# A change to a kernel

A Trainium2 kernel in raw Bass for eight cores. Each change is traced through the code before it is run; then its result is given, and at the end why.

## The inputs

From the reference program:

~~~python
D_MODEL = 1024
BATCH = 16
SEQ = 256
DEPTH = 2
DEC_BATCH = 2
DEC_SEQ = 4096
PAST_LEN = 512
GRID_W = 64
N_ADA = 6
D_FF = 4 * D_MODEL
EPS = 1e-6
NEG_INF = -1e30
Q_BLOCK = 128
ROPE_THETA = 10000.0
POOL_WIDTH = D_MODEL // 2
POOL_WINDOWS = (2, 4, 8, 16)
N_POOL_GROUPS = len(POOL_WINDOWS)
POOL_GROUP = POOL_WIDTH // N_POOL_GROUPS
MLA_HEADS = 8
MLA_NOPE = 64
MLA_ROPE = 32
MLA_QK = MLA_NOPE + MLA_ROPE
MLA_V = 64
Q_LORA = 256
KV_LORA = 128
SPLIT0 = (POOL_WIDTH, POOL_WIDTH + Q_LORA, POOL_WIDTH + Q_LORA + KV_LORA)
IN0_WIDTH = POOL_WIDTH + Q_LORA + KV_LORA + MLA_ROPE
OUT0_WIDTH = POOL_WIDTH + MLA_HEADS * MLA_V
NA_HEADS = 16
NA_HEAD_DIM = D_MODEL // NA_HEADS
NA_KH = 8
NA_KW = 16
def setup_inputs(seed: int = 0) -> dict:
    key = jax.random.key(seed)
    keys = jax.random.split(key, 48)
    counter = [0]
    def nk():
        counter[0] += 1
        return keys[counter[0] - 1]
    def nrm(shape, s=1.0):
        return s * jax.random.normal(nk(), shape, jnp.float32)
    def dense(shape, fan_in, s=1.0):
        return nrm(shape, s * fan_in ** -0.5)
    def gain(shape):
        return 1.0 + nrm(shape, 0.05)
    return {
        "x_prompt": nrm((BATCH, SEQ, D_MODEL)),
        "x_sample": nrm((DEC_BATCH, DEC_SEQ, D_MODEL)),
        "cache_l0_mla_ckv": nrm((DEC_BATCH, PAST_LEN, KV_LORA)),
        "cache_l0_mla_krope": nrm((DEC_BATCH, PAST_LEN, MLA_ROPE)),
        "cache_l1_na_k": nrm((DEC_BATCH, PAST_LEN, NA_HEADS, NA_HEAD_DIM)),
        "cache_l1_na_v": nrm((DEC_BATCH, PAST_LEN, NA_HEADS, NA_HEAD_DIM)),
        "c": nrm((DEC_BATCH, D_MODEL)),
        "c_ctx": nrm((D_MODEL,)),
        "w_ada_l0": dense((D_MODEL, N_ADA * D_MODEL), D_MODEL, 0.5),
        "b_ada_l0": nrm((N_ADA * D_MODEL,), 0.02),
        "norm_mix_l0": gain((D_MODEL,)),
        "norm_mlp_l0": gain((D_MODEL,)),
        "w_mlp1_l0": dense((D_MODEL, D_FF), D_MODEL),
        "w_mlp2_l0": dense((D_FF, D_MODEL), D_FF),
        "w_in_l0": dense((D_MODEL, IN0_WIDTH), D_MODEL),
        "q_lora_norm_l0": gain((Q_LORA,)),
        "kv_lora_norm_l0": gain((KV_LORA,)),
        "w_q_up_l0": dense((Q_LORA, MLA_HEADS * MLA_QK), Q_LORA),
        "w_kv_up_l0": dense((KV_LORA, MLA_HEADS * (MLA_NOPE + MLA_V)), KV_LORA),
        "mla_q_norm_l0": gain((MLA_QK,)),
        "mla_k_norm_l0": gain((MLA_QK,)),
        "w_pool_l0": dense((N_POOL_GROUPS, POOL_GROUP, POOL_GROUP), POOL_GROUP),
        "pool_scale_l0": gain((POOL_WIDTH,)),
        "w_out_l0": dense((OUT0_WIDTH, D_MODEL), OUT0_WIDTH),
        "w_ada_l1": dense((D_MODEL, N_ADA * D_MODEL), D_MODEL, 0.5),
        "b_ada_l1": nrm((N_ADA * D_MODEL,), 0.02),
        "norm_mix_l1": gain((D_MODEL,)),
        "norm_mlp_l1": gain((D_MODEL,)),
        "w_mlp1_l1": dense((D_MODEL, D_FF), D_MODEL),
        "w_mlp2_l1": dense((D_FF, D_MODEL), D_FF),
        "w_in_l1": dense((D_MODEL, 3 * D_MODEL), D_MODEL),
        "na_q_norm_l1": gain((NA_HEAD_DIM,)),
        "na_k_norm_l1": gain((NA_HEAD_DIM,)),
        "rel_bias_l1": nrm((NA_HEADS, 2 * NA_KH - 1, 2 * NA_KW - 1), 0.2),
        "w_out_l1": dense((D_MODEL, D_MODEL), D_MODEL),
    }
~~~

## The kernel

This version passes the check below. Parts that the changes do not touch are left out, as marked.

~~~python
import numpy as np
from contextlib import ExitStack
import concourse.bass as bass
import concourse.mybir as mybir
from concourse.bass_utils import run_bass_kernel_spmd
F32 = mybir.dt.float32
BF16 = mybir.dt.bfloat16
AF = mybir.ActivationFunctionType
ALU = mybir.AluOpType
AXX = mybir.AxisListType.X
D = 1024
EPS = 1e-6
# ... lines 13 to 23 left out
        self.sem, self.marks, self.known, self.step = sem, marks, known, step
# ... lines 25 to 29 left out
    def at(self, *key):
        return self.marks[key] if self.known else self.step
# ... lines 32 to 45 left out
def na_chunks():
    out = []
    for m in range(12):
        ra, rb = na_rows(2 * m), na_rows(2 * m + 1)
        out.append((m, min(ra[0], rb[0]) if rb else ra[0], max(ra[1], rb[1]) if rb else ra[1]))
# ... lines 51 to 55 left out
A_ADD, G_ADD = (0, 1, 3, 4, 6, 7), (2, 5)
N_ORDER, N_SLOT = (2, 0, 1, 3, 4, 5, 6, 7), (0, 1, 2, 0, 1, 2, 0, 1)
def a_add(name):
    if name[0] == "c":
        return tuple(range(8))
    return N_ORDER if name == "p" else A_ADD
# ... lines 62 to 69 left out
def pool_parts(b):
# ... lines 71 to 73 left out
    for wt in range(4 * (b - 1) - 1, min(4 * b, 11) + 1):
        out.append((16 if wt < 0 else 4 + wt, {2: 3, 9: 4}.get(wt, 0), (wt - 4 * (b - 1)) * 128))
    return out
def band_cut(g, b, kind, first):
    half = WINS[g] // 2
    lo, hi = first - (half - 1), first + 128 + half
    if b == 0:
        s = first // 256 * 256
# ... lines 82 to 87 left out
def tasks(g):
    h, u = unit(g)
    out = []
    j, r = divmod(u, 6)
    if h == 0 and j < 8:
        kb = KBO[j + 2]
        if r == 0:
            out.append(("K", 0, kb))
        elif r < 5:
            out.append(("V", kb * 4 + r - 1))
        elif j % 2 == 1:
            out.append(("Q", 1, j // 2))
    if h and h < 7 and u in (10, 22, 34, 46):
        out.append(("Q", h + 1, (u - 10) // 12))
    if h % 2 == 1 and h < 7 and r == 2 and 1 <= j <= 8:
        out.append(("K", h // 2 + 1, KBO[j - 1]))
# ... lines 104 to 113 stand in the diff
def ada_piece(n):
    n += 4
    return n // 12, n % 12
PRO = [("Q", 0, 1), ("K", 0, 0), ("Q", 0, 2), ("K", 0, 1), ("Q", 0, 3)] + [("V", t) for t in range(8)] + [("Q", 0, 0)]
PRO_BANK = (7, 0, 6, 1, 2)
PREP = list(PRO)
for g_ in range(8 * UNITS):
    PREP += [t for t in tasks(g_) if t[0] != "A" or t[2] == 0]
PREP_AT = {(k[:2] if k[0] in "AT" else k): i for i, k in enumerate(PREP)}
def prep_bank(key):
    i = PREP_AT[key]
    return PRO_BANK[i % 5] if i < len(PRO) else 7
def prep_before(key):
    i = PREP_AT[key]
    if i < len(PRO):
        return PREP[i - 5] if i >= 5 else None
# ... lines 130 to 132 left out
def emit(book, known):
    nc = bass.Bass("TRN2", target_bir_lowering=False)
    def din(name, shape):
        return nc.dram_tensor(name, list(shape), F32, kind="ExternalInput").ap()
    def dout(name, shape):
        return nc.dram_tensor(name, list(shape), F32, kind="ExternalOutput").ap()
# ... lines 139 to 177 left out
    with ExitStack() as st:
        psum = st.enter_context(nc.psum_tensor("psum", [128, 4096], F32))
# ... lines 180 to 272 left out
        ntmp[0].append(put("tmp_m3", 512))
        top[0] = X0
        KTL.append([put("KTL%d" % (2 + i), NTOK, BF16) for i in range(2)])
        QTL.append([put("QTL%d" % (2 + i), 1536, BF16) for i in range(2)])
        PL, E32 = [put("PL%d" % i, 1024, BF16) for i in range(4)], [put("E%d" % i, 1024) for i in range(2)]
        T1 = [put("T%d" % i, 1024) for i in range(2)]
# ... lines 279 to 281 left out
        ag_f.append([put("act1_%d" % i, 4 * 1536, BF16) for i in range(2)])
        mtmp.append([put("relu1_%d" % i, 512) for i in range(2)])
        assert top[0] <= R0
        top[0] = R4
        mh_f.append(put("h_mlp1", 8 * 1536, BF16))
        nsq.append(put("sq_m1", 4096, BF16))
        ntmp.append([put("tmp_m1%d" % i, 512) for i in range(3)])
        nrs.append([put("rs_m1%d" % i, 512) for i in range(2)])
# ... lines 290 to 314 left out
        xr_in, out_mm, out_ev = [sig("xr_in%d" % i, 16) for i in range(4)], sig("out_mm"), sig("out_ev")
        m1, relu, asq, m2, m2_ev = sig("m1"), sig("relu"), sig("asq"), sig("m2"), sig("m2_ev")
# ... lines 317 to 322 left out
        ev1, d_ln, d_rc, nr1, l_o, l_oe = sig("ev1"), sig("d_ln"), sig("d_rc"), sig("nr1"), sig("l_o"), sig("l_oe")
        y_st = sig("y_st", 16)
        segs = {0: [(tb * 512, NB[tb], cond_of(tb)) for tb in range(4)], 1: [(0, 512, 0), (512, 512, 1), (1024, 512, 1)]}
        def mlp_bufs(layer):
            ns = len(segs[layer])
# ... lines 328 to 330 left out
            return ns, hv, ag
# ... lines 332 to 335 left out
        for layer in range(2):
# ... lines 337 to 339 left out
            ns, hv, _ = mlp_bufs(layer)
            for si, (c0, n, cd) in enumerate(segs[layer]):
                NORMS["m%d.%d" % (layer, si)] = (XT[layer][:, :, c0:c0 + n], hv[:, :, si * 512:si * 512 + n], n, layer, 4, 3, cd, nsq[layer], ntmp[layer], nrs[layer],
# ... lines 343 to 371 left out
        def z_use(key, bank):
            ZUSE.append((key, bank))
        for i, name in enumerate(BLK):
            if name in KB_OF:
                EUSE.append(("k", i))
                RS2.append(("k", i))
            if i < 4:
                EUSE.append(("q", i))
                RS2.append(("q", i))
# ... lines 381 to 390 left out
            if kstat_at(i) is not None:
                STAT += [("k", kstat_at(i), a) for a in range(4)]
                EUSE.append(("r", kstat_at(i)))
                for a in range(4):
                    z_use(("k", kstat_at(i), a), 4 + a % 2)
            if 1 <= i <= 4:
                for t in range(4 * i - 4, 4 * i):
                    for half in range(2):
                        z_use(("qs", t, half), 6 - t % 2 * 2 + half)
                    STAT.append(("q", t))
            if i in (6, 7):
                EUSE.append(("tr", "q" if i == 6 else 0))
        EUSE.append(("r", 9))
# ... lines 404 to 414 left out
        W_ORDER = [w % g for g in range(8) for w in ("m1.0.%d", "m2.0.%d")]
        W_ORDER += ["qk.0", "v.0", "qk.1", "v.1", "qk.2", "v.2", "qk.3", "v.3", "wo.0", "wo.1"]
        W_ORDER += [w % g for g in range(8) for w in ("m1.1.%d", "m2.1.%d")]
# ... lines 418 to 481 left out
        def tasks1(g):
            c, s = divmod(g, 22)
            out = []
            if c and s < 3:
                out.append((("st", "ln", "ev")[s], c) + KQ1[6])
# ... lines 487 to 489 left out
            if r == 0:
                if j >= 2:
                    out.append(("ev", c + 1) + KQ1[j - 2])
                if j:
                    out.append(("sq", c + 1) + KQ1[j - 1])
                if c < 6 and 1 <= j <= 4:
                    out.append(("ve", c // 2 + 1, (c % 2) * 4 + j - 1))
            if r == 1 and j:
                out.append(("st", c + 1) + KQ1[j - 1])
            if r < 2 and j < 7:
                out.append(("kq", c + 1) + KQ1[j] + (r,))
            if r == 2:
                if j:
                    out.append(("ln", c + 1) + KQ1[j - 1])
                if c < 6 and j < 4:
                    out.append(("va", c // 2 + 1, (c % 2) * 4 + j))
# ... lines 506 to 508 left out
        for g_ in range(176):
            for t_ in tasks1(g_):
                if t_[0] == "st":
                    B7.append(t_)
                elif t_[0] == "va":
                    B7.append(("v",) + t_[1:])
# ... lines 515 to 572 left out
        def tensor(eng):
            def mm(out, lhsT, rhs, start, stop):
                return eng.matmul(out, lhsT=lhsT, rhs=rhs, start=start, stop=stop)
            def norm(name):
                n, sqb, bank = NORMS[name][2], NORMS[name][7], NORMS[name][10]
                sqv = sqb[:, 0:8 * n].rearrange("p (c t) -> p c t", c=8)
                i = N_AT[name]
                if i and NORMS[N_LIST[i - 1]][10] == bank:
                    eng.wait_ge(n_ln.sem, n_ln.at(N_LIST[i - 1]))
                for c in range(8):
                    if c in A_SQ:
                        eng.wait_ge(n_sqa.sem, n_sqa.at(name, c))
                    else:
                        eng.wait_ge(n_sqg.sem, n_sqg.at(name, c))
                    t = mm(PB[bank][:, 0:n], ones_b, sqv[:, c, :], c == 0, c == 7)
                t.then_inc(n_ss.sem, n_ss.up(name))
# ... lines 589 to 703 left out
            def pool(g):
# ... lines 705 to 714 left out
                for b in range(4):
# ... lines 716 to 718 left out
                    for n, (tile, kind, first) in enumerate(parts):
                        k0, k1, c0, c1 = band_cut(g, b, kind, first)
# ... lines 721 to 739 left out
            def ada_mms(m, lo, hi):
                layer, pc = m // 12, m % 12
                bank = PB[7] if m >= 4 else PB[4 + m % 2]
                if lo == 0:
                    eng.wait_ge(w_in[ada_slot(m)].sem, w_in[ada_slot(m)].at("ada", m))
                for kc in range(lo, hi):
                    t = mm(bank[0:2, :], csb[:, kc, :], ada_w[ada_slot(m)][:, kc, :], kc == 0, kc == 7)
                if hi == 8:
                    t.then_inc(ada_mm.sem, ada_mm.up(m))
# ... lines 749 to 754 left out
            def prep_free(key):
# ... lines 756 to 777 left out
                elif p[0] == "A":
                    eng.wait_ge(ada_row.sem, ada_row.at(p[1] + 4))
                elif p[0] == "T":
# ... lines 781 to 783 left out
            def prep(task):
                kind = task[0]
                if kind == "K":
                    _, p, kb = task
                    prep_free(task)
                    t = mm(PB[prep_bank(task)], wkvup[:, p * 128:(p + 1) * 128], ckvn[:, blk(kb)], True, True)
                    t.then_inc(pk_mm.sem, pk_mm.up(p, kb))
                elif kind == "V":
                    t_ = task[1]
                    prep_free(task)
                    t = mm(PB[prep_bank(task)], ckvn[:, t_ * 128:(t_ + 1) * 128], wkvup[:, 512:1024], True, True)
                    t.then_inc(pv_mm.sem, pv_mm.up(t_))
                elif kind == "Q":
                    _, h, tb = task
                    prep_free(task)
                    for kc in range(2):
                        t = mm(PB[prep_bank(task)][:, 0:NB[tb]], wqup[:, kc, h * 128:(h + 1) * 128], qln[:, kc, own(tb)], kc == 0, kc == 1)
                    t.then_inc(pq_mm.sem, pq_mm.up(h, tb))
                elif kind == "A":
# ... lines 803 to 809 stand in the diff
                    h = task[1]
                    g = h * UNITS + UNITS - 1
                    prep_free(task)
                    for s in range(2):
                        for c in range(2):
                            t = mm(PB[7][:, s * 256:(s + 1) * 256], v_ones(h, 16 + 2 * s + c), PT[g % 3][:, (2 * s + c) * 256:(2 * s + c + 1) * 256],
                                   c == 0, c == 1)
                    t.then_inc(pv.sem, pv.up(g))
            def scores(g):
                h, u = unit(g)
                p, hh = divmod(h, 2)
                j = u // 6
                if u % 6 == 0:
                    eng.wait_ge(pk_ev.sem, pk_ev.at(p, KBO[j]))
                    eng.wait_ge(pk_ro.sem, pk_ro.at(p, KBO[j]))
                if u == 0:
# ... lines 826 to 841 left out
                    b = q0 // 512 - 1
                    if h and t_ == 0:
                        eng.wait_ge(raw_ev.sem, raw_ev.at(h - 1, b + 1))
                    if h == 0 and b in (0, 2):
                        if t_ == 8:
                            eng.wait_ge(a_one.sem, a_one.at())
                        if t_ < 8:
                            eng.wait_ge(pv_eva.sem, pv_eva.at(t_))
                        else:
                            eng.wait_ge(pv_evd.sem, pv_evd.at(t_))
                    t = mm(PB[b][:, 0:n], v_ones(h, t_), PT[g % 3][:, col:col + n], t_ == 0, t_ == 39)
                t.then_inc(pv.sem, pv.up(g))
            def mlp(layer):
                ns, hv, ag = mlp_bufs(layer)
                def up(g):
                    w1n = "m1.%d.%d" % (layer, g)
# ... lines 858 to 863 stand in the diff
                            i = (g * ns + si) * 4 + j
                            if i >= 4:
                                eng.wait_ge(relu.sem, relu.at(layer, i - 4))
                            n = segs[layer][si][1]
                            for c in range(8):
                                t = mm(PB[i % 4][:, 0:n], w1[:, c, j * 128:(j + 1) * 128], hv[:, c, si * 512:si * 512 + n], c == 0, c == 7)
                            t.then_inc(m1.sem, m1.up(layer, i))
                def down(g):
                    w2n = "m2.%d.%d" % (layer, g)
                    w2 = wview(w2n, 4, 1024)
                    eng.wait_ge(w_sig(w2n).sem, w_sig(w2n).at(w2n))
                    for si in range(ns):
                        eng.wait_ge(asq.sem, asq.at(layer, (g * ns + si) * 4 + 3))
                        n = segs[layer][si][1]
                        for m in range(8):
                            i = (g * ns + si) * 8 + m
                            if i >= 4:
                                eng.wait_ge(m2_ev.sem, m2_ev.at(layer, i - 4))
                            for j in range(4):
                                t = mm(PB[4 + i % 4][:, 0:n], w2[:, j, m * 128:(m + 1) * 128], ag[g % 2][:, j, si * 512:si * 512 + n], j == 0, j == 3)
                            t.then_inc(m2.sem, m2.up(layer, i))
                        if layer == 0 and g == 7 and si:
                            norm("c%d" % (si - 1))
# ... lines 887 to 894 left out
            for m in range(4):
                if m >= 2:
                    eng.wait_ge(ada_row.sem, ada_row.at(m - 2))
                ada_mms(m, 0, 8)
# ... lines 899 to 901 left out
                if m == 0:
                    norm("p")
            for i, name in enumerate(BLK):
                if i and i + 1 < len(BLK):
                    norm(BLK[i + 1])
# ... lines 907 to 910 left out
                if i == 0:
                    norm("w0")
# ... lines 913 to 952 left out
                for task in tasks(g):
                    prep(task)
            eng.wait_ge(wo_in.sem, wo_in.at(1))
            for tb in range(4):
                if tb == 0:
                    eng.wait_ge(mx_ev.sem, mx_ev.at(3, 3))
                eng.wait_ge(nrm.sem, nrm.at(7, tb))
                for m in range(8):
                    i = tb * 8 + m
                    if i >= 4:
                        eng.wait_ge(out_ev.sem, out_ev.at((i - 4) // 8, (i - 4) % 8))
                    for k in range(8):
                        rhs = po[:, k, own(tb)] if k < 4 else attn[:, k - 4, own(tb)]
                        t = mm(PB[3 + i % 4][:, 0:NB[tb]], wout[k // 4][:, k % 4, m * 128:(m + 1) * 128], rhs, k == 0, k == 7)
                    t.then_inc(out_mm.sem, out_mm.up(tb, m))
                if tb == 0:
# ... lines 969 to 975 stand in the diff
                i = KQ_AT[key]
                w = wview("qk.%d" % (c // 2), 8, 512)
                cols, n, _ = kq_cols(kind, j)
                col = (c % 2) * 256 + (128 if kind == "k" else 0)
                if lo == 0:
                    if kq_before(i):
                        eng.wait_ge(l_ev.sem, l_ev.at(*kq_before(i)))
                    if (kind, j) == ("k", 0):
                        wn = "qk.%d" % (c // 2)
                        eng.wait_ge(w_sig(wn).sem, w_sig(wn).at(wn))
                for kc in range(lo, hi):
                    t = mm(kq_bank(*key)[:, 0:n], w[:, kc, col:col + 128], hT1[:, kc, cols], kc == 0, kc == 7)
                if hi == 8:
                    t.then_inc(l_p.sem, l_p.up(*key))
            def kq_ones(c, kind, j):
                key = (c, kind, j)
# ... lines 992 to 1081 left out
            for tb in range(4):
# ... lines 1083 to 1085 left out
                if tb == 0:
                    norm("c3")
# ... lines 1088 to 1109 left out
                        kq_mm(*task[1:4], 4 * task[4], 4 * task[4] + 4)
                    elif task[0] == "va":
                        v_mm(task[1], task[2], 0)
                        v_mm(task[1], task[2], 1)
            values1(175)
            for n in range(2):
                eng.wait_ge(w_sig("wo.%d" % n).sem, w_sig("wo.%d" % n).at("wo.%d" % n))
            for qi in range(3):
                eng.wait_ge(nr1.sem, nr1.at(7, qi))
                for m in range(8):
                    i = qi * 8 + m
                    if i >= 4:
                        eng.wait_ge(l_oe.sem, l_oe.at((i - 4) // 8, (i - 4) % 8))
                    for k in range(8):
                        w = wview("wo.%d" % (k // 4), 4, 1024)
                        t = mm(PB[i % 4], w[:, k % 4, m * 128:(m + 1) * 128], attn1[:, k, blk(qi)], k == 0, k == 7)
# ... lines 1126 to 1132 stand in the diff
                return eng.scalar_tensor_tensor(out=out, in0=in0, scalar=scalar, in1=in1, op0=op0, op1=op1)
            def mul(out, a, b):
                return eng.tensor_tensor(out=out, in0=a, in1=b, op=ALU.mult)
            def norm(name, order=N_ORDER):
                x, _, n, layer, a, _, cd, _, tm, rss, _ = NORMS[name]
                eng.wait_ge(n_rs.sem, n_rs.at(name))
                for c in order:
                    p = tmp_before(name, c)
                    if p:
                        h_done(eng, *p)
                    t = stt(tm[N_SLOT[c]][:, 0:n], x[:, c, :], MOD(layer, a, cd)[:, c:c + 1],
                            rss[N_AT[name] % 2][:, 0:n], ALU.mult, ALU.mult)
                    t.then_inc(n_t.sem, n_t.up(name, c))
            def norm_c(name, c):
                x, _, n, layer, a, _, cd, _, tm, rss, _ = NORMS[name]
                eng.wait_ge(n_rs.sem, n_rs.at(name))
# ... lines 1149 to 1244 left out
            def prep(task):
# ... lines 1246 to 1263 left out
                elif kind == "Q":
                    _, h, tb = task
                    i, bank, q = Q_AT[task], PB[prep_bank(task)], QT[h % 2]
                    if h >= 2:
                        eng.wait_ge(s_mm.sem, s_mm.at((h - 1) * UNITS - 1))
                    eng.wait_ge(pq_mm.sem, pq_mm.at(h, tb))
                    eng.wait_ge(rq_in[i % 2].sem, rq_in[i % 2].at(i))
                    if tb == 0:
                        t = stt(q[0:96, blk(0)], bank[0:96, :], V_GQ[0:96, :], RQ[i % 2][0:96, :], ALU.mult, ALU.mult)
                        t.then_inc(pq_t.sem, pq_t.up(h, tb))
                        return
                    j, n = P_AT[task], NB[tb]
                    stt(q[0:64, own(tb)], bank[0:64, 0:n], V_GQ[0:64, :], RQ[i % 2][0:64, 0:n], ALU.mult, ALU.mult)
                    eng.wait_ge(rp_in[j % 2].sem, rp_in[j % 2].at(j))
                    if j:
                        eng.wait_ge(pq_ro.sem, pq_ro.at(*P_USE[j - 1][1:]))
# ... lines 1280 to 1286 stand in the diff
                    ada_sum(m)
                    if m % 12 == 11:
                        eng.wait_ge(ada_add.sem, ada_add.at(m))
                        if m // 12:
                            gains(1, 1, V_NMIX[1])
                        gains(m // 12, 4, V_NMLP[m // 12])
            def evacuate(h, qb):
                g = h * UNITS + (UNITS - 2 if qb else UNITS - 1)
                eng.wait_ge(pv.sem, pv.at(g))
                if h:
                    eng.wait_ge(nrm.sem, nrm.at(h - 1, qb))
                n = NB[qb]
                eng.tensor_copy(out=raw[qb][:, 0:n], in_=PB[qb - 1 if qb else 7][:, 0:n]).then_inc(raw_ev.sem, raw_ev.up(h, qb))
            def normalize(h, qb):
                v, o, n = slice(64 * (h % 2), 64 * (h % 2) + 64), slice(64 - 64 * (h % 2), 128 - 64 * (h % 2)), NB[qb]
                eng.wait_ge(raw_ev.sem, raw_ev.at(h, qb))
# ... lines 1303 to 1305 left out
                eng.reciprocal(out=rden[v, 0:n], in_=raw[qb][o, 0:n]).then_inc(rec.sem, rec.up(h, qb))
                eng.wait_ge(rec.sem, rec.at(h, qb))
                t = mul(attn[v, h // 2, own(qb)], raw[qb][v, 0:n], rden[v, 0:n])
                t.then_inc(nrm.sem, nrm.up(h, qb))
            def add_x(out, ps, layer, kind, cd, m):
                return stt(out, ps, MOD(layer, kind, cd)[:, m:m + 1], out, ALU.mult, ALU.add)
            def mlp(layer):
                ns, _, ag = mlp_bufs(layer)
                def up(g):
                    for si in range(ns):
                        if g >= 2:
                            eng.wait_ge(m2.sem, m2.at(layer, ((g - 2) * ns + si) * 8 + 7))
                        for j in range(4):
                            i = (g * ns + si) * 4 + j
                            eng.wait_ge(relu.sem, relu.at(layer, i))
                            n = segs[layer][si][1]
# ... lines 1322 to 1327 stand in the diff
                            i = (g * ns + si) * 8 + m
                            eng.wait_ge(m2.sem, m2.at(layer, i))
                            if g:
                                eng.wait_ge(m2_ev.sem, m2_ev.at(layer, i - 8 * ns))
                            t = add_x(XT[layer][:, m, c0:c0 + n], PB[4 + i % 4][:, 0:n], layer, 5, cd, m)
                            t.then_inc(m2_ev.sem, m2_ev.up(layer, i))
                            if layer == 0 and g == 7 and si >= 2 and m >= 4:
                                norm_c("c%d" % (si - 2), C_DVE[m - 4])
                up(0)
                for g in range(1, 8):
                    up(g)
                    down(g - 1)
                down(7)
            eng.wait_ge(c_pool.sem, c_pool.at("ident"))
            eng.tensor_copy(out=ident_b, in_=ident_f).then_inc(c_dve.sem, c_dve.up())
            for m in range(4):
# ... lines 1344 to 1351 left out
            norm("p")
            for i, name in enumerate(BLK):
                if i == 4:
                    norm("o0", N_ORDER[:5])
                    k_stat(2)
                    norm("o0", N_ORDER[5:])
                elif i + 1 < len(BLK):
                    norm(BLK[i + 1])
# ... lines 1360 to 1392 left out
                        evacuate(h - 1, qb)
                    evacuate(h - 1, 0)
                for task in tasks(g):
                    prep(task)
                if h and u in NRM_UNIT:
                    normalize(h - 1, NRM_UNIT[u])
            for qb in (1, 2, 3, 0):
                evacuate(7, qb)
            for qb in (0, 1, 2, 3):
                normalize(7, qb)
            eng.wait_ge(ada_add.sem, ada_add.at("g", 0, 4))
            for tb in range(4):
                eng.wait_ge(xr_in[tb].sem, xr_in[tb].at())
                for m in range(8):
                    eng.wait_ge(out_mm.sem, out_mm.at(tb, m))
                    t = add_x(xT[:, m, own(tb)], PB[3 + (tb * 8 + m) % 4][:, 0:NB[tb]], 0, 2, cond_of(tb), m)
# ... lines 1409 to 1415 stand in the diff
                    norm_c(name, c)
            def kq_evac(c, kind, j):
                key = (c, kind, j)
                i = KQ_AT[key]
                rs, bank = rs1[i % 3], kq_bank(*key)
                _, n, cols = kq_cols(kind, j)
                eng.wait_ge(l_rs.sem, l_rs.at(*key))
                if c >= 2 and (kind, j) == ("k", 0):
                    eng.wait_ge(s1.sem, s1.at((c - 1) * 22 - 1))
                if c == 1 and (kind, j) == ("k", 0):
                    eng.wait_ge(x_sp.sem, x_sp.at(3))
                if (kind, j) == ("k", 0):
                    if c:
                        eng.wait_ge(l_kst.sem, l_kst.at(c - 1))
                    stt(kf, bank, V_NGK, rs, ALU.mult, ALU.mult).then_inc(l_kf.sem, l_kf.up(c))
                g = V_NGK if kind == "k" else V_NGQ
# ... lines 1432 to 1491 left out
                    elif task[0] == "ve":
                        v_evac1(*task[1:])
                if kind == "l":
                    tabled(g)
                if g % 22 in (17, 20):
                    normalize1(c, 0 if g % 22 == 17 else 1)
                if g % 22 == 5 and c:
                    normalize1(c - 1, 2)
            evacuate1(7, 1, 2)
            normalize1(7, 2)
            for qi in range(3):
                eng.wait_ge(x_re[qi].sem, x_re[qi].at())
                for m in range(8):
                    eng.wait_ge(l_o.sem, l_o.at(qi, m))
                    t = add_x(xT1[:, m, blk(qi)], PB[(qi * 8 + m) % 4], 1, 2, 0 if qi == 0 else 1, m)
# ... lines 1507 to 1513 stand in the diff
                if bias is None:
                    return eng.activation(out=out, in_=in_, func=func, scale=scale)
                return eng.activation(out=out, in_=in_, func=func, bias=bias, scale=scale)
            def x_ready(name):
                if name in BLK:
                    i = BLK.index(name)
                    eng.wait_ge(x_in[i % 2].sem, x_in[i % 2].at(name))
                elif name[:2] == "m0":
                    eng.wait_ge(out_ev.sem, out_ev.at(int(name[3]), 7))
                elif name[0] == "c":
                    eng.wait_ge(m2_ev.sem, m2_ev.at(0, 231 + 8 * int(name[1])))
                elif name[:2] == "m1":
                    eng.wait_ge(l_oe.sem, l_oe.at(int(name[3]), 7))
            def norm_sq(name):
                x, _, n, _, _, _, _, sqb, _, _, _ = NORMS[name]
                sqv = sqb[:, 0:8 * n].rearrange("p (c t) -> p c t", c=8)
                x_ready(name)
                if N_AT[name]:
                    eng.wait_ge(n_ss.sem, n_ss.at(N_LIST[N_AT[name] - 1]))
                for c in A_SQ:
                    act(sqv[:, c, :], x[:, c, :], AF.Square).then_inc(n_sqa.sem, n_sqa.up(name, c))
            def norm_rs(name):
                _, _, n, _, _, _, _, _, _, rss, bank = NORMS[name]
                i = N_AT[name]
                rsv = rss[i % 2][:, 0:n]
                eng.wait_ge(n_ss.sem, n_ss.at(name))
                if i >= 2:
                    scaled(eng, N_LIST[i - 2])
                act(rsv, PB[bank][:, 0:n], AF.Ln, bias=eps_t[:, 0:1], scale=1.0 / D).then_inc(n_ln.sem, n_ln.up(name))
                eng.wait_ge(n_ln.sem, n_ln.at(name))
                act(rsv, rsv, AF.Exp, scale=-0.5).then_inc(n_rs.sem, n_rs.up(name))
            def norm_add(name, only=None):
                _, h, n, layer, ga, sh, cd, _, tm, _, _ = NORMS[name]
                if name in BLK and BLK.index(name) >= 2 and only in (None, A_ADD[:1], A_ADD[:2]):
                    h_free(eng, BLK.index(name) - 2)
                if name == "c0":
                    eng.wait_ge(m1.sem, m1.at(0, 127))
                for c in a_add(name) if only is None else only:
                    if name[0] == "c":
                        scale = 1.0
                        if c in C_DVE:
                            eng.wait_ge(n_t.sem, n_t.at(name, c))
                        else:
                            eng.wait_ge(n_tg.sem, n_tg.at(name, c))
                            scale = MOD(layer, ga, cd)[:, c:c + 1]
                        t = act(h[:, c, :], tm[c_slot(c)][:, 0:n], AF.Identity, bias=MOD(layer, sh, cd)[:, c:c + 1], scale=scale)
                        t.then_inc(n_ha.sem, n_ha.up(name, c))
                        continue
                    eng.wait_ge(n_t.sem, n_t.at(name, c))
                    t = act(h[:, c, :], tm[N_SLOT[c]][:, 0:n], AF.Identity, bias=MOD(layer, sh, cd)[:, c:c + 1])
                    t.then_inc(n_ha.sem, n_ha.up(name, c))
            def kv_sq(i, part):
                if part:
# ... lines 1567 to 1637 left out
                    eng.wait_ge(r_add.sem, r_add.at(3 if key == 0 else 9))
                act(v, v, AF.Ln, bias=eps_t[:, 0:1], scale=1.0 / 96).then_inc(c_ln.sem, c_ln.up(key))
                eng.wait_ge(c_ln.sem, c_ln.at(key))
                act(v, v, AF.Exp, scale=-0.5).then_inc(c_rs.sem, c_rs.up(key))
            def v_evac(t_):
                eng.wait_ge(pv_mm.sem, pv_mm.at(t_))
                t = eng.copy(out=v_heads(t_), in_=PB[prep_bank(("V", t_))].rearrange("p (a c d) -> p a c d", a=4, c=2))
                t.then_inc(pv_eva.sem, pv_eva.up(t_))
            def mlp(layer):
                ns = len(segs[layer])
                for g in range(8):
                    for si in range(ns):
                        for j in range(4):
                            i = (g * ns + si) * 4 + j
                            eng.wait_ge(m1.sem, m1.at(layer, i))
                            if i >= 2:
# ... lines 1654 to 1659 stand in the diff
            norm_sq("p")
            norm_rs("p")
            eng.wait_ge(ada_add.sem, ada_add.at(3))
            norm_add("p")
            for i, name in enumerate(BLK):
                after = BLK[i + 1] if i + 1 < len(BLK) else None
                if i == 0:
                    norm_sq("w0")
                elif after:
                    norm_rs(after)
                if name in KB_OF:
                    kv_sq(i, 0)
                if i == 0:
                    kv_sq(0, 1)
                    q_sq(0, 0)
                    q_sq(0, 1)
                    norm_rs("w0")
                if after:
                    norm_add(after, A_ADD[:2])
# ... lines 1679 to 1683 left out
                if after:
                    norm_add(after, A_ADD[2:3])
                if 0 < i < 4:
                    q_sq(i, 0)
                if after:
                    norm_add(after, A_ADD[3:4])
# ... lines 1690 to 1693 left out
                if after:
                    norm_add(after, A_ADD[4:])
# ... lines 1696 to 1701 left out
                if i + 2 < len(BLK):
                    norm_sq(BLK[i + 2])
# ... lines 1704 to 1717 left out
                    close(0)
            eng.wait_ge(pd_mm.sem, pd_mm.at(3, 3))
            act(Vh[:, 0:V_EARLY, :, 64:128], ones_b[:, 0:64].unsqueeze(1).unsqueeze(1).to_broadcast([128, V_EARLY, 4, 64]), AF.Copy).then_inc(
                a_one.sem, a_one.up())
            k_stat(9)
            for task in PRO[5:]:
                if task[0] == "V":
                    v_evac(task[1])
            close(1)
            for g in range(8 * UNITS):
                b = s_bank(g)
                eng.wait_ge(s_mm.sem, s_mm.at(g))
                if g >= 3:
                    eng.wait_ge(pv.sem, pv.at(g - 3))
                out, src = PT[g % 3], psum[:, b * 512:b * 512 + 1024]
                if unit(g)[1] < UNITS - 1 and unit(g)[1] % 3 == 2:
# ... lines 1734 to 1743 stand in the diff
                key = (c, kind, j)
                i, n = KQ_AT[key], kq_cols(kind, j)[1]
                eng.wait_ge(l_p.sem, l_p.at(*key))
                if i >= 2:
                    eng.wait_ge(l_ss.sem, l_ss.at(*KQS[i - 2]))
                act(sqp[i % 2][:, 0:n], kq_bank(*key)[:, 0:n], AF.Square).then_inc(l_sq.sem, l_sq.up(*key))
            def kq_rs(c, kind, j):
                key = (c, kind, j)
                i, n = KQ_AT[key], kq_cols(kind, j)[1]
                rs = rs1[i % 3][:, 0:n]
                eng.wait_ge(l_ss.sem, l_ss.at(*key))
                if i >= 3:
                    eng.wait_ge(l_ev.sem, l_ev.at(*KQS[i - 3]))
                act(rs, st_bank(*key)[:, 0:n], AF.Ln, bias=eps_t[:, 0:1], scale=1.0 / 64).then_inc(l_ln.sem, l_ln.up(*key))
                eng.wait_ge(l_ln.sem, l_ln.at(*key))
# ... lines 1759 to 1772 left out
            norm_sq("c0")
            for tb in range(4):
                if tb < 3:
                    norm_rs("c%d" % tb)
                    norm_sq("c%d" % (tb + 1))
                    norm_add("c%d" % tb)
            kq_sq(0, "k", 0)
            norm_rs("c3")
            kq_sq(0, "q", 0)
            for tb in range(4):
# ... lines 1783 to 1788 left out
                if tb < 2:
                    norm_add("c3", range(4 * tb, 4 * tb + 4))
            table(0)
            eng.wait_ge(x_sp.sem, x_sp.at(3))
            for g in range(176):
# ... lines 1794 to 1799 left out
                    dst = E32[le % 2][:, 0:width1(kind, qb, n)]
                else:
                    if g >= 4:
                        eng.wait_ge(pv1.sem, pv1.at(g - 4))
                    dst = PL[g % 4]
                act(dst, src, AF.Exp, scale=SC1).then_inc(e1.sem, e1.up(g))
                for task in tasks1(g):
                    if task[0] == "sq":
                        kq_sq(*task[1:])
                    elif task[0] == "ln":
                        kq_rs(*task[1:])
                if i == 7 and 2 * c + hh < 15:
                    table(2 * c + hh + 1)
                if g % 22 in (16, 19):
                    den(c, 0 if g % 22 == 16 else 1)
                if g % 22 == 4 and c:
# ... lines 1816 to 1825 stand in the diff
            def mul(out, a, b):
                return eng.tensor_tensor(out=out, in0=a, in1=b, op=ALU.mult)
            def norm_sq(name):
                x, _, n, _, _, _, _, sqb, _, _, _ = NORMS[name]
                sqv = sqb[:, 0:8 * n].rearrange("p (c t) -> p c t", c=8)
                if name in BLK:
                    i = BLK.index(name)
                    eng.wait_ge(x_in[i % 2].sem, x_in[i % 2].at(name))
                elif name[:2] == "m0":
                    eng.wait_ge(out_ev.sem, out_ev.at(int(name[3]), 7))
                elif name[0] == "c":
                    eng.wait_ge(m2_ev.sem, m2_ev.at(0, 231 + 8 * int(name[1])))
                elif name[:2] == "m1":
                    eng.wait_ge(l_oe.sem, l_oe.at(int(name[3]), 7))
                if N_AT[name]:
                    eng.wait_ge(n_ss.sem, n_ss.at(N_LIST[N_AT[name] - 1]))
                for c in G_SQ:
                    mul(sqv[:, c, :], x[:, c, :], x[:, c, :]).then_inc(n_sqg.sem, n_sqg.up(name, c))
# ... lines 1844 to 1851 left out
            def norm_add(name):
                _, h, n, layer, _, sh, cd, _, tm, _, _ = NORMS[name]
                if name in BLK and BLK.index(name) >= 2:
                    h_free(eng, BLK.index(name) - 2)
                for c in G_ADD:
                    eng.wait_ge(n_t.sem, n_t.at(name, c))
                    t = eng.tensor_scalar(out=h[:, c, :], in0=tm[N_SLOT[c]][:, 0:n], scalar1=MOD(layer, sh, cd)[:, c:c + 1],
                                          scalar2=None, op0=ALU.add)
                    t.then_inc(n_hg.sem, n_hg.up(name, c))
# ... lines 1861 to 1874 left out
            def prep(task):
# ... lines 1876 to 1896 left out
                elif kind == "T" and task[1] + 6 < 24:
                    ada_load(task[1] + 6)
                elif kind == "T":
# ... lines 1900 to 1913 left out
            def weight_done(name):
                if name[:2] == "m1":
                    layer, g = int(name[3]), int(name[5])
                    eng.wait_ge(m1.sem, m1.at(layer, (g + 1) * 4 * len(segs[layer]) - 1))
# ... lines 1918 to 1926 left out
            def mlp(layer, lo, hi):
                for g in range(lo, hi):
                    weight("m1.%d.%d" % (layer, g), d_mlp1[layer][:, g * 512:(g + 1) * 512].rearrange("(c p) n -> p c n", p=128))
# ... lines 1930 to 1944 left out
            norm_sq("p")
# ... lines 1946 to 1954 left out
            norm_sq("w0")
            for i, name in enumerate(BLK):
                if i + 1 < len(BLK):
                    norm_add(BLK[i + 1])
                if i + 2 < len(BLK):
                    norm_sq(BLK[i + 2])
# ... lines 1961 to 1978 left out
            norm_sq("m0.0")
            for tb in range(4):
                if tb < 3:
                    norm_sq("m0.%d" % (tb + 1))
                norm_add("m0.%d" % tb)
# ... lines 1984 to 2007 left out
            norm_sq("c0")
            for tb in range(4):
                if tb < 3:
                    norm_sq("c%d" % (tb + 1))
# ... lines 2012 to 2039 left out
            for si in range(3):
                norm_sq("m1.%d" % si)
                if si:
                    norm_add("m1.%d" % (si - 1))
            norm_add("m1.2")
            mlp(1, 1, 8)
        def sync(eng):
# ... lines 2047 to 2173 left out
            for si, (c0, out, col) in enumerate(STORES):
                eng.wait_ge(m2_ev.sem, m2_ev.at(1, (21 + si) * 8 + 7))
                eng.dma_start(out=out[:, :, col:col + 512], in_=xT1[:, :, c0:c0 + 512]).then_inc(y_st.sem, y_st.up(si))
# ... lines 2177 to 2190 left out
def _pvec(v, n):
    return np.ascontiguousarray(np.asarray(v, np.float32).reshape(n, 128).T)
# ... lines 2193 to 2203 left out
def _band(first, last):
    out = []
    for w in WINS:
        half = w // 2
        a = np.zeros((128, 128 + w - 1), np.float32)
        for j in range(128):
            for o in range(j - half + 1, j + half + 1):
                lo, hi = o - half, o - half + w
                n = min(hi, 128) - lo if last else hi - (max(lo, 0) if first else lo)
                a[j, o + half - 1] = 1.0 / n - (1.0 if o == j else 0.0)
        out.append(a)
    return np.concatenate(out, axis=1)
def _prep_inputs(inp):
# ... lines 2217 to 2273 left out
    for core in range(8):
# ... lines 2275 to 2296 left out
        m["cache_ckvT"] = np.ascontiguousarray(g["cache_l0_mla_ckv"][b].T)
        m["cache_kropeT"] = np.ascontiguousarray(g["cache_l0_mla_krope"][b].T)
        pm = np.ones((128, 17), f32)
        pm[:, 4:16] = np.repeat(inside, 64).reshape(12, 128).T
# ... lines 2301 to 2314 left out
        maps.append(m)
    return maps
_NC_CACHE = {}
def kernel(**inputs):
# ... lines 2319 to 2328 left out
    ckv = np.concatenate([R[c]["ckv_new"].T.reshape(2, 256, 128) for c in range(8)], axis=0)
    kr = np.concatenate([R[c]["krope_new"].T.reshape(2, 256, 32) for c in range(8)], axis=0)
# ... lines 2331 to 2334 left out
~~~

## The check

Each version is built for the chip and then run in the instruction-level simulator with its race detector on. The run must end, and the outputs must be finite and agree with the reference within bounds. A version can fail by a data race, a semaphore race, a deadlock, NaN or inf, wrong values, a read of memory that it has not written, or a refusal by the build. The simulator fills memory that was never written with NaN and refuses most reads of bytes that still belong to an earlier tile. The race detector takes semaphore waits and drains, with what follows from them, as order. Queue order serves between TensorE's matmuls and transposes, except in the row-tile case below; on another engine it does not order a compute instruction's write after an earlier compute instruction's read, whatever the distance. It also counts as data races, when nothing orders them, two engines on one PSUM bank and 32-partition quadrant, reads included; two matmuls from different row tiles of one tiling mode into one bank and quadrant; and two Pool instructions in which different Q7 cores both read or both write the same 16 partitions, the cores being counted from each operand's start partition. A wait on an engine's compute instruction covers its earlier compute instructions. Most reads of SBUF or PSUM bytes last written under another tensor's name are refused, padding included.

## Change 1, to the kernel above

~~~diff
--- before.py
+++ after.py
@@ -104,10 +104,10 @@
     if h % 2 == 0 and h and u in (2, 8):
         out.append(("K", h // 2, KBO[8 if u == 2 else 9]))
     if 1 <= h <= 5:
-        first = 3 if h % 2 else 12
+        first = 4 if h % 2 else 13
         k, part = divmod(u - first, 12)
-        if u >= first and k < 4 and part < 5:
-            out.append(("A" if part < 4 else "T", (h - 1) * 4 + k, part))
+        if u >= first and k < 4 and part < 4:
+            out.append(("A" if part < 3 else "T", (h - 1) * 4 + k, part))
     if u == UNITS - 1:
         out.append(("P", h))
     return out
@@ -803,7 +803,7 @@
                     _, n, part = task
                     if part == 0:
                         prep_free(task[:2])
-                    ada_mms(n + 4, 2 * part, 2 * part + 2)
+                    ada_mms(n + 4, 3 * part, min(3 * part + 3, 8))
                 elif kind == "T":
                     ada_turn(task[1] + 4)
                 else:
@@ -858,6 +858,8 @@
                     w1 = wview(w1n, 8, 512)
                     eng.wait_ge(w_sig(w1n).sem, w_sig(w1n).at(w1n))
                     for si in range(ns):
+                        if g == 0 and si == 1:
+                            norm("m%d.%d" % (layer, ns - 1))
                         if g == 0:
                             h_ready(eng, "m%d.%d" % (layer, si))
                         for j in range(4):
@@ -969,7 +971,6 @@
                     eng.wait_ge(raw_ev.sem, raw_ev.at(7, 0))
                 if tb:
                     norm("m0.%d" % (tb - 1))
-            norm("m0.3")
             mlp(0)
             def kq_mm(c, kind, j, lo, hi):
                 key = (c, kind, j)
@@ -1126,7 +1127,6 @@
                     t.then_inc(l_o.sem, l_o.up(qi, m))
                 if qi:
                     norm("m1.%d" % (qi - 1))
-            norm("m1.2")
             mlp(1)
         def vector(eng):
             def stt(out, in0, scalar, in1, op0, op1):
@@ -1280,7 +1280,7 @@
                     stt(rotA[LO, 0:n], bank[LO, 0:n], V_GQ[LO, :], RP[j % 2][LO, 0:n], ALU.mult, ALU.mult)
                     t = stt(rotB[LO, 0:n], bank[RO, 0:n], V_GQS[RO, :], RP[j % 2][RO, 0:n], ALU.mult, ALU.mult)
                     t.then_inc(pq_t.sem, pq_t.up(h, tb))
-                elif kind == "A" and task[2] == 3:
+                elif kind == "A" and task[2] == 2:
                     ada_row_copy(task[1] + 4)
                 elif kind == "T":
                     m = task[1] + 4
@@ -1322,6 +1322,8 @@
                             r = mtmp[layer][i % 2][:, 0:n]
                             t = mul(ag[g % 2][:, j, si * 512:si * 512 + n], r, r)
                             t.then_inc(asq.sem, asq.up(layer, i))
+                            if g == 0 and si == 1 and j < 3:
+                                norm("m%d.%d" % (layer, ns - 1), N_ORDER[3 * j:3 * j + 3])
                 def down(g):
                     for si, (c0, n, cd) in enumerate(segs[layer]):
                         for m in range(8):
@@ -1409,7 +1411,6 @@
                     t.then_inc(out_ev.sem, out_ev.up(tb, m))
                 if tb:
                     norm("m0.%d" % (tb - 1))
-            norm("m0.3")
             mlp(0)
             for name in ("c2", "c3"):
                 for c in C_DVE:
@@ -1507,7 +1508,6 @@
                     t.then_inc(l_oe.sem, l_oe.up(qi, m))
                 if qi:
                     norm("m1.%d" % (qi - 1))
-            norm("m1.2")
             mlp(1)
         def scalar(eng):
             def act(out, in_, func, bias=None, scale=1.0):
@@ -1654,6 +1654,10 @@
                                 eng.wait_ge(asq.sem, asq.at(layer, i - 2))
                             n = segs[layer][si][1]
                             act(mtmp[layer][i % 2][:, 0:n], PB[i % 4][:, 0:n], AF.Relu).then_inc(relu.sem, relu.up(layer, i))
+                            if g == 0 and si == 1 and j:
+                                norm_add("m%d.%d" % (layer, ns - 1), A_ADD[2 * j - 2:2 * j])
+                        if g == 0 and si == 0:
+                            norm_rs("m%d.%d" % (layer, ns - 1))
             eng.wait_ge(cond_in.sem, cond_in.at())
             act(csb, cond_f.rearrange("p (c k) -> p c k", k=2), AF.Silu).then_inc(silu.sem, silu.up())
             eng.wait_ge(c_pool.sem, c_pool.at("all"))
@@ -1734,10 +1738,9 @@
                     out, src = out[:, 0:896].rearrange("p (k q) -> p k q", k=2), src.rearrange("p (k q) -> p k q", k=2)[:, :, 0:448]
                 act(out, src, AF.Exp, scale=SC0).then_inc(s_exp.sem, s_exp.up(g))
             norm_sq("m0.0")
-            for tb in range(4):
+            for tb in range(3):
                 norm_rs("m0.%d" % tb)
-                if tb < 3:
-                    norm_sq("m0.%d" % (tb + 1))
+                norm_sq("m0.%d" % (tb + 1))
                 norm_add("m0.%d" % tb)
             mlp(0)
             def kq_sq(c, kind, j):
@@ -1816,10 +1819,9 @@
                     den(c - 1, 2)
             den(7, 2)
             norm_sq("m1.0")
-            for si in range(3):
+            for si in range(2):
                 norm_rs("m1.%d" % si)
-                if si < 2:
-                    norm_sq("m1.%d" % (si + 1))
+                norm_sq("m1.%d" % (si + 1))
                 norm_add("m1.%d" % si)
             mlp(1)
         def gpsimd(eng):
~~~

### Trace

1. The hunks, in order.
 - `tasks`: ada starts move from 3/12 to 4/13, with three "A" parts instead of four, then "T".
 - Tensor `prep`: parts cover kc 0-3, 3-6, 6-8 into bank 7.
 - Tensor `up(0)`: `norm("m%d.%d" % (layer, ns - 1))` now sits before segment 1 (m0.3 for layer 0, m1.2 for layer 1).
 - Tensor: `norm("m0.3")` and `norm("m1.2")` go from before `mlp`.
 - Vector: the ada row copy moves to part 2. The last norm's eight products are split 3/3/2 after the `asq` of segment 1, j = 0, 1, 2. The old `norm` calls go.
 - Scalar: `norm_rs` of the last norm follows segment 0, its adds follow the Relus of segment 1, and the earlier loops lose their last trip.

2. Ada window: can another bank 7 task fall between parts? For odd h, A runs at u = 4, 5, 6 and T at 7, then 16-19, 28-31, 40-43. K lands at u = 8, 14, ..., 50 and Q at 10, 22, 34, 46. None falls inside. For even h the windows are 13-16, 25-28, 37-40, 49-52, against K at 2, 8 and the same Q units; none falls inside. The first part moves past no other task, so the `PREP` order is the same. The last part was 3+3 = 6 and is now 4+2 = 6; T was 3+4 = 7 and is now 4+3 = 7.

3. Ada sums: part 0 gives kc 0, 1, 2 with start at kc 0; part 1 gives 3, 4, 5; part 2 gives `range(6, min(9, 8))`, kc 6, 7. `if hi == 8` fires once, so `ada_mm` rises once per piece, and the vector `task[2] == 2` copy matches. All eight chunks are summed once.

4. Moved norm, the cycle across engines in layer 0. Tensor runs i = 0..3 without relu waits, then `norm("m0.3")`, whose squares come from scalar and gpsimd calls that stay before their `mlp`. Scalar does Relus 0..3, then `norm_rs`. Its `scaled(eng, N_LIST[i - 2])` concerns m0.1, whose vector products precede `mlp`.
 - At segment 1, vector does i = 4 and then c = 2, 0, 1. Scalar does Relu 5 before it asks for c = 0, 1. Vector does i = 5, then 3, 4, 5: slots 0 and 1 need scalar's adds of 0 and 1, issued after Relu 5, and slot 2 needs gpsimd's add of 2.
 - Scalar's Relu 6 waits `asq` 4, already met, then it adds 3, 4. Vector takes 6, 7 after i = 6, and scalar adds 6, 7 after Relu 7, which waits for `asq` 5. No cycle appears here.
 - Gpsimd's `norm_add("m0.3")` now needs `m1` progress, so the first weight must be issued before it. In layer 1 the later `mlp(1, 1, 8)` suggests that g = 0 goes earlier. The issue point in layer 0 is left out, and no verdict is taken from it.

5. Coverage: `N_ORDER[0:3]`, `[3:6]`, `[6:9]` give (2,0,1), (3,4,5), (6,7), all eight. Scalar's slices of `A_ADD` give (0,1), (3,4), (6,7), and gpsimd keeps (2,5). The operands are the same as before, so legality is unchanged.

6. Bank of the moved norm: its index is left out. In layer 0 the wait `raw_ev.at(7, 0)` before the first m0 norm concerns bank 7, which points to 7. `down(0)` reaches bank 7 at i = 3, after `up(0)` has passed `h_ready` for m0.3. That follows the scaling, hence the Ln that read the bank.

7. Which waits went with the removed tensor `norm("m1.2")`? It waited for `n_sqa` of m1.2, and scalar's squares follow `x_ready`, that is `l_oe.at(2, 7)`. So before the change the first MLP matmul came after vector had read every output bank of the layer 1 projection. Is that order given elsewhere now?
 - The projection writes `PB[i % 4]` with `if i >= 4: eng.wait_ge(l_oe.sem, ...)`. At the last, i = 23, it waits for i = 19. Reads of i = 20, 21, 22, 23 (banks 0..3) are not waited for.
 - Next at qi = 2 is `norm("m1.1")`. Its squares need `l_oe.at(1, 7)`, i = 15, and its bank wait concerns m1.0.
 - Then `up(0)`: the weight wait, then `h_ready(eng, "m1.0")`. Vector's products for m1.0 follow the qi = 1 reads, ending at i = 15; scalar's and gpsimd's adds follow the squares of m1.1, again i = 15.
 - Then i = 0: `if i >= 4` is false, and `mm(PB[0][:, 0:n], w1..., c == 0, ...)` writes bank 0, all quadrants. Vector's `add_x(xT1[:, m, blk(qi)], PB[(qi * 8 + m) % 4], ...)` at qi = 2, m = 4 reads bank 0. Nothing printed orders the two.

8. Could the weight wait supply it? It waits on a load issued by gpsimd. A load queued before gpsimd's `norm_sq("m1.0")` would have to wait on the end of the projection to help. The issue lines are left out, but the prefetch that `mlp(1, 1, 8)` implies gives no ground for such a wait.

9. Layer 0, the same test. The projection uses `PB[3 + i % 4]`: i = 28 (tb 3, m 4) is in bank 3, and the final wait, at i = 31, covers i = 27. `norm("m0.2")` reaches only `out_ev.at(2, 7)`, i = 23. `h_ready` of m0.0 reaches tb = 1. MLP i = 3 then writes `PB[3]` without a wait, while vector's read of i = 28 is open. The moved norm, which waits for the m0.3 squares and so `out_ev.at(3, 7)`, comes only after i = 3. This is the earlier of the two places. Vector is probably ahead in time, with three groups of matmuls between, but no semaphore says so.

10. The Trainium skill's PSUM page says that two engines on one bank and quadrant collide and that the hardware does not arbitrate, so PSUM must be guarded by bank and quadrant. The removed norm was that guard. The ada regrouping and the split norm hold up. The likeliest first failure is the race detector reporting the first MLP layer's bank 3 write against vector's residual-add read, with banks 0..3 in layer 1 open in the same way. The left-out weight issue order in layer 0 remains the main doubt, as a possible deadlock.

Verdict before the run: it fails with a data race (chance of passing: 7 in 100).

### Result

The version failed with a data race.

~~~text
PsumBankConflict: PSUM bank conflict (core 0): PE WRITE(psum) and the earlier DVE READ(psum) both use PSUM bank 3, partitions 0-31, and nothing orders them: the earlier instruction is DVE instruction #604 and engine PE is only synchronized with DVE instructions through #603.
Prior Instruction I-14089 : DVE TensorScalarPtr out=[dt.float32@xT_58_set+9472:[[15872, 128], [1, 448]]] in=[dt.float32@psum_set+1536:[[4096, 128], [1, 448]], dt.float32@mods_51_set+41:[[192, 128], [2, 1]], dt.float32@xT_58_set+9472:[[15872, 128], [1, 448]]] op0=AluOpType.mult reverse0=False op1=AluOpType.add reverse1=False apply_transpose=False is_tensor_scalar_addr=False is_scalar_tensor_tensor=True is_tensor_tensor_scan=False negate_second_output=False  update:S[out_ev]++1
Current Instruction I-5200 :  PE Matmult out=[dt.float32@psum_set+1536:[[4096, 128], [1, 512]]] in=[dt.bfloat16@h_mlp_123_set:[[15872, 128], [1, 512]], dt.bfloat16@w2_56_set+384:[[4096, 128], [1, 128]]] start_tensor_calc=True stop_tensor_calc=False tile_size=(128, 128) tile_position=(0, 0) 
~~~

## Trying a fix

Step 9 found this fault. DVE #604 reads bank 3 (`psum_set+1536`) with 448 columns: the add of tb 3, m 4, i = 28. PE, synchronized through #603, writes that bank at MLP i = 3 (`w2_56_set+384`). Step 7's layer 1 banks need waits too; bank-exact waits keep the norm moved.

~~~diff
--- before.py
+++ after.py
@@ -867,4 +867,8 @@
                             if i >= 4:
                                 eng.wait_ge(relu.sem, relu.at(layer, i - 4))
+                            elif layer:
+                                eng.wait_ge(l_oe.sem, l_oe.at(2, 4 + i))
+                            elif i == 3:
+                                eng.wait_ge(out_ev.sem, out_ev.at(3, 4))
                             n = segs[layer][si][1]
                             for c in range(8):
~~~

Layer 0 bank 3 now waits for its last residual add, and layer 1 banks 0 to 3 wait for m 4 to 7 of qi 2. Vector issues all these adds before its `mlp`, so no cycle arises. The run reached MLP i = 3, so the first layer 0 weight was issued in time. What remains is a left-out buffer overlap, or the layer 1 weight order, that the earlier norm had covered. Chance of passing: 83 in 100.

The patched version passed the check.

The run confirms that the check's fault in layer 0 is gone; the patched version was not run on a chip. The patch cures it with bank-exact waits that add no more order than the banks need. It gives up only the overlap of those MLP matmuls with the residual adds that still read their banks. The layer 1 waits, which mend the same slip by the code, were not tested alone.

## Why change 1 failed

The deciding rule is the one on the Trainium skill's PSUM page: two engines may not use one bank and quadrant unordered. Before the change `norm("m0.3")` and `norm("m1.2")` stood before `mlp` on the tensor engine, and their squares follow `x_ready`, so the last residual adds were done.

On a chip an overlap raises a collision and spoils the read, and a matmul that runs first overwrites the unread sum; not run.

The trace in hindsight. The forecast of a data race in layer 0 was right, and steps 9 and 10, which decide it, hold. Step 9's "three groups of matmuls between" is short: projection groups 29 to 31, `norm("m0.2")` and MLP groups 0 to 2 all lie between. Step 8 and the weight doubt in step 4 rested on left-out gpsimd lines, and step 6 guessed the norm's bank. The patched version keeps the split norm and the ada regrouping and passed, so the check found no deadlock or bank fault in them. Step 7's second place, in layer 1, was not reached by the failing run; the printed code bears it out, except that the lines that issue the weight loads are left out, and the patched version orders it.

To carry over. When a norm or other block is moved past matmuls, list the waits inside it, including those reached through another engine's semaphores. Then check the first uses of each PSUM bank and buffer after its old place against the last reads and writes of it by another engine.
